# A change to a kernel

A Trainium2 kernel in Tile for eight cores. Each change is traced through the code before it is run; then its result is given, and at the end why.

## The inputs

From the reference program:

~~~python
D_MODEL = 2048
BATCH = 1
SEQ = 512
DEPTH = 1
CHUNK = 64
Q_BLOCK = 128
SB_HEADS = 8
SB_HEAD_DIM = 128
SB_WIDTH = SB_HEADS * SB_HEAD_DIM
SA_HEADS = 8
SA_HEAD_DIM = 128
SA_WIDTH = SA_HEADS * SA_HEAD_DIM
IDX_HEADS = 16
IDX_DIM = 64
TOPK_MAX = 256
RMS_EPS = 1e-6
IN_WIDTH = 4 * SB_WIDTH + 4 * SA_WIDTH + IDX_HEADS * IDX_DIM + IDX_DIM + IDX_HEADS + 2 * D_MODEL
kernel_name = "hybrid_stickbreak_dsa_gated_block"
_drawn_inputs = setup_float32
def setup_float32(seed: int = 0) -> dict:
    key = jax.random.key(0)
    ks = jax.random.split(key, 7)
    x = jax.random.normal(ks[0], (BATCH, SEQ, D_MODEL), jnp.float32)
    norm_gain = 1.0 + 0.01 * jax.random.normal(ks[1], (DEPTH, D_MODEL), jnp.float32)
    w_in = jax.random.normal(ks[2], (DEPTH, D_MODEL, IN_WIDTH), jnp.float32) * D_MODEL ** -0.5
    w_branch_sb = jax.random.normal(ks[3], (DEPTH, SB_WIDTH, D_MODEL), jnp.float32) * SB_WIDTH ** -0.5
    w_branch_sa = jax.random.normal(ks[4], (DEPTH, SA_WIDTH, D_MODEL), jnp.float32) * SA_WIDTH ** -0.5
    w_out = jax.random.normal(ks[5], (DEPTH, D_MODEL, D_MODEL), jnp.float32) * D_MODEL ** -0.5
    final_norm_gain = 1.0 + 0.01 * jax.random.normal(ks[6], (D_MODEL,), jnp.float32)
    return {"x": x, "norm_gain": norm_gain, "w_in": w_in, "w_branch_sb": w_branch_sb,
            "w_branch_sa": w_branch_sa, "w_out": w_out, "final_norm_gain": final_norm_gain}
def setup_float32(seed=0):
    import zlib
    import numpy as np
    out = dict(_drawn_inputs(seed))
    spreads = {}
    factors = {'norm_gain': 3.462, 'final_norm_gain': 5.574}
    for name, (base, spread) in spreads.items():
        noise = np.random.default_rng([zlib.crc32(name.encode()), seed]).standard_normal(out[name].shape)
        drawn = base * np.exp(spread * noise) if base else spread * noise
        out[name] = __import__('jax').numpy.asarray(drawn.astype(out[name].dtype))
    for name, factor in factors.items():
        out[name] = (out[name] * factor).astype(out[name].dtype)
    return out
def setup_inputs():
    return {k: jnp.asarray(v).astype(jnp.bfloat16) for k, v in setup_float32(0).items()}
~~~

## The kernel

This version passes the check below.

~~~python
import numpy as np
import concourse.bass as bass
from concourse import mybir
from concourse.masks import make_identity
BF = mybir.dt.bfloat16
F32 = mybir.dt.float32
ACT = mybir.ActivationFunctionType
ALU = mybir.AluOpType
AX = mybir.AxisListType
GROUPS = [list(range(8))]
NEG = -1.0e30
GONE = -3.0e38
GONE_T = -2.0e38
def input_shard_spec():
    cols = ("core_a", "core_b", "hbm")
    return {
        "x": (None, cols, None),
        "w_branch_sb": (None, None, cols),
        "w_branch_sa": (None, None, cols),
        "w_out": (None, None, cols),
        "final_norm_gain": (cols,),
    }
def kernel(tc, ins, outs):
    nc = tc.nc
    x, w_in, out = ins["x"][0], ins["w_in"][0], outs[0][0]
    P, S, D, KT = 128, 512, 2048, 16
    wv_all = w_in.rearrange("(k p) c -> p k c", p=P)
    pid_s = nc.sync.partition_id()
    slopes = np.exp2(-(np.arange(8, dtype=np.float32) + 1.0))
    cst_np = np.zeros((8, P, 4), np.float32)
    cst_np[:, :, 0] = slopes[:, None]
    cst_np[:, :, 1] = (64.0 * (np.arange(8) + 1.0))[:, None]
    cst_d = nc.inline_tensor(cst_np, name="percore")
    with tc.sbuf_pool(name="const", bufs=1) as cp, tc.sbuf_pool(name="act", bufs=1) as ap, \
            tc.sbuf_pool(name="wts", bufs=4) as wp, tc.sbuf_pool(name="tmp", bufs=2) as tp, \
            tc.psum_pool(name="mm", bufs=3) as mmp, tc.psum_pool(name="tps", bufs=2) as tpp, \
            tc.psum_pool(name="at", bufs=2) as atp, tc.psum_pool(name="acc", bufs=1) as accp:
        G_SB, G_SA = 9296, 11344
        xown = tp.tile([64, D], BF, tag="big4", name="xown")
        nc.sync.dma_start(out=xown[:], in_=x[:, :])
        gnat = cp.tile([KT, P], BF, name="gnat")
        nc.sync.dma_start(out=gnat[:], in_=ins["norm_gain"][0].rearrange("(k p) -> k p", p=P))
        w_kw = cp.tile([P, KT, 80], BF, name="w_kw")
        nc.sync.dma_start(out=w_kw[:], in_=wv_all[:, :, 9216:9296])
        def load_w(col0, stride=P, after=None):
            t = wp.tile([P, KT, P], BF, tag="w", name="w_in")
            if after is not None:
                nc.gpsimd.tensor_copy(out=t[0:1, 0, 0:1], in_=after)
            nc.sync.dma_start(out=t[:], in_=wv_all[:, :, bass.ds(pid_s * stride + col0, P)])
            return t
        w_qi = wp.tile([P, KT, P], BF, tag="w", name="w_qi")
        def load_qi(k0, k1):
            nc.sync.dma_start(out=w_qi[:, k0:k1, :], in_=wv_all[:, k0:k1, bass.ds(pid_s * P + 8192, P)])
        cst = cp.tile([P, 16], F32, name="cst")
        nc.sync.dma_start(out=cst[:, 0:4], in_=cst_d[bass.ds(pid_s, 1), :, :].rearrange("o p f -> (o p) f"))
        load_qi(0, 4)
        ident = cp.tile([P, P], BF, name="ident")
        make_identity(nc, ident[:])
        ET = mybir.EngineType
        order = tc.manual_schedule(engines={ET.PE, ET.Activation, ET.DVE})
        order.__enter__()
        early = tc.manual_schedule(engines={ET.Pool, ET.SP})
        early.__enter__()
        warm = atp.tile([P, S], F32, tag="at", name="warm")
        def warmup(n):
            for _ in range(n):
                nc.tensor.matmul(warm[:, 0:P], lhsT=ident[:], rhs=ident[:], start=True, stop=True)
        warmup(10)
        xo = cp.tile([P, KT, 64], BF, name="xo")
        xops = [tpp.tile([P, 8, P], BF, tag="tps", name="xops") for _ in range(2)]
        def x_transposes(k0, k1):
            for k in range(k0, k1):
                nc.tensor.transpose(xops[k // 8][:, k % 8, 0:64], xown[:, k * P:(k + 1) * P], ident[0:64, 0:64])
        x_transposes(0, 8)
        nc.vector.tensor_copy(out=xo[:, 0:4, :], in_=xops[0][:, 0:4, 0:64])
        nc.scalar.copy(out=w_qi[0:1, 4, 0:1], in_=xops[0][0:1, 7, 0:1])
        load_qi(4, 8)
        gps = accp.tile([P, 8, P], BF, tag="acc", name="gps")
        nc.tensor.transpose(gps[:, 0, 0:KT], gnat[:], ident[0:KT, 0:KT])
        gT = cp.tile([P, KT], F32, name="gT")
        nc.vector.tensor_copy(out=gT[:], in_=gps[:, 0, 0:KT])
        x_transposes(8, 16)
        xgf = cp.tile([P, KT, 64], F32, tag="t_w_branch_sb", name="xgf")
        xg2 = cp.tile([P, 2, KT, 64], BF, name="xg2")
        for g in range(2):
            ks = slice(8 * g, 8 * g + 8)
            nc.vector.tensor_tensor(out=xgf[:, ks], in0=xops[g][:, :, 0:64],
                                    in1=gT[:, ks].unsqueeze(2).to_broadcast([P, 8, 64]), op=ALU.mult)
            nc.scalar.copy(out=xg2[:, 0, ks], in_=xgf[:, ks])
            if g == 0:
                nc.scalar.copy(out=xo[:, 4:8, :], in_=xops[0][:, 4:8, 0:64])
                nc.scalar.copy(out=w_qi[0:1, 8, 0:1], in_=xo[0:1, 4, 0:1])
                load_qi(8, 16)
        wq2 = cp.tile([P, 2, KT, P], BF, tag="big_e", name="wq2")
        def fold_wq(c):
            for j in range(5):
                k = 4 * c + j
                if j < 4:
                    nc.vector.tensor_scalar(out=wq2[:, 0, k, :], in0=w_qi[:, k, :], scalar1=gT[:, k:k + 1],
                                            scalar2=None, op0=ALU.mult)
                if j > 0:
                    nc.vector.scalar_tensor_tensor(out=wq2[:, 1, k - 1, :], in0=w_qi[:, k - 1, :],
                                                   scalar=gT[:, k - 1:k], in1=wq2[:, 0, k - 1, :], op0=ALU.mult,
                                                   op1=ALU.subtract)
        fold_wq(0)
        nc.vector.tensor_copy(out=xo[:, 8:16, :], in_=xops[1][:, :, 0:64])
        xR = cp.tile([P, 4, 8, 4, 64], BF, tag="big_d", name="xR")
        xov = xo[:].rearrange("p (c k) f -> p c (k f)", c=4)
        with tc.collective(replica_groups=GROUPS, shared_outs=[xR[:]], sems=4, stream="x") as cc:
            def send_x(c):
                return cc.remote_dma_broadcast_einops(xR[:, c].rearrange("p r k f -> p r (k f)"), xov[:, c],
                                                      remote_sem=cc.sems[c], repeat="R p f -> S p R f")
            inc = [send_x(0), send_x(1)]
            identf = cp.tile([P, P], F32, name="identf")
            make_identity(nc, identf[:])
            onesf = cp.tile([P, P], F32, name="onesf")
            nc.gpsimd.memset(onesf[:], 1.0)
            epst = cp.tile([P, 16], F32, name="epst")
            nc.gpsimd.memset(epst[:], -0.5)
            dist = cp.tile([P, S], F32, name="dist")
            nc.gpsimd.iota(dist[:], pattern=[[-1, S]], base=384, channel_multiplier=1,
                           allow_small_or_imprecise_dtypes=True)
            kio = cp.tile([64, S], F32, name="kio")
            nc.gpsimd.iota(kio[:], pattern=[[1, S]], base=0, channel_multiplier=0, allow_small_or_imprecise_dtypes=True)
            nv = cp.tile([64, S], F32, name="nv")
            nc.gpsimd.tensor_scalar(out=nv[:], in0=kio[:], scalar1=cst[0:64, 1:2], scalar2=None, op0=ALU.is_ge)
            inc += [send_x(2), send_x(3)]
            nc.gpsimd.tensor_tensor(out=xg2[:, 1], in0=xgf[:], in1=xg2[:, 0], op=ALU.subtract)
            for c in range(4):
                cc.wait_inc(cc.sems[c], inc[c], acquire=[xR[:, c]])
        def xr(k):
            return xR[:, k // 4, :, k % 4, :]
        xT = cp.tile([P, KT, S], BF, tag="big_b", name="xT")
        def gain_x(k, eng):
            dst = xT[:, k, :].rearrange("p (r f) -> p r f", r=8)
            if eng == "v":
                nc.vector.tensor_scalar(out=dst, in0=xr(k), scalar1=gT[:, k:k + 1], scalar2=None, op0=ALU.mult)
            else:
                nc.scalar.activation(out=dst, in_=xr(k), func=ACT.Copy, scale=gT[:, k:k + 1])
        ssq_t = cp.tile([64, 16], F32, name="ssq")
        ssq = ssq_t[:, 0:1]
        sq = tp.tile([64, D], BF, tag="big4", name="sq")
        nc.scalar.activation(out=sq[:], in_=xown[:], func=ACT.Square, accum_out=ssq)
        ms_t = cp.tile([64, 16], F32, name="ms")
        ms = ms_t[:, 0:1]
        rso_t = cp.tile([64, 16], F32, name="rso")
        rso = rso_t[:, 0:1]
        dg = cp.tile([64, 64], F32, name="dg")
        fold_wq(1)
        nc.vector.tensor_scalar(out=ms, in0=ssq, scalar1=1.0 / D, scalar2=1e-6, op0=ALU.mult, op1=ALU.add)
        nc.gpsimd.tensor_tensor(out=rso, in0=ms, in1=epst[0:64, 0:1], op=ALU.pow)
        kst = ap.tile([P, 8, 2, 64], BF, name="kst")
        nc.gpsimd.memset(kst[64:128, :, 1, :], 0.0)
        w_ksb = wp.tile([P, KT, P], BF, tag="w", name="w_in")
        nc.vector.tensor_copy(out=w_ksb[0:1, 0, 0:1], in_=wq2[0:1, 1, 7, 0:1])
        nc.sync.dma_start(out=w_ksb[:], in_=wv_all[:, :, bass.ds(pid_s * P + 1024, P)])
        fold_wq(2)
        nc.vector.tensor_scalar(out=dg[:], in0=identf[0:64, 0:64], scalar1=rso, scalar2=None, op0=ALU.mult)
        gain_x(2, "v")
        gain_x(3, "v")
        fold_wq(3)
        for c in range(4):
            gain_x(4 * c, "a")
            gain_x(4 * c + 1, "a")
        bias = cp.tile([P, S], F32, name="bias")
        nc.scalar.activation(out=bias[:], in_=dist[:], func=ACT.Abs, scale=cst[:, 0:1])
        esel = cp.tile([P, P], BF, name="esel")
        nc.gpsimd.tensor_scalar(out=esel[:], in0=ident[:], scalar1=NEG, scalar2=None, op0=ALU.mult)
        ipair = cp.tile([P, 64], F32, name="ipair")
        nc.gpsimd.tensor_tensor(out=ipair[:], in0=identf[:, 0:64], in1=identf[:, 64:128], op=ALU.add)
        mneg = cp.tile([64, S], F32, name="mneg")
        nc.gpsimd.tensor_scalar(out=mneg[:], in0=nv[:], scalar1=NEG, scalar2=None, op0=ALU.mult)
        warmup(22)
        pk = atp.tile([P, S], F32, tag="at", name="pk")
        def pk_half(l):
            for k in range(KT):
                nc.tensor.matmul(pk[0:80, 0:64], lhsT=w_kw[:, k, :], rhs=xg2[:, l, k, :],
                                 start=(l == 0 and k == 0), stop=(l == 1 and k == KT - 1))
        ps_qi = mmp.tile([P, S], F32, tag="mm", name="ps_qi")
        def qi_chunk(c):
            for k in range(4 * c, 4 * c + 4):
                for l in range(2):
                    nc.tensor.matmul(ps_qi[:], lhsT=wq2[:, l, k, :], rhs=xr(k), start=(k == 0 and l == 0),
                                     stop=(k == KT - 1 and l == 1))
        qi_chunk(0)
        qi_chunk(1)
        pk_half(0)
        qi_chunk(2)
        pk_half(1)
        rown = cp.tile([P, 64], F32, name="rown")
        rps = atp.tile([P, S], F32, tag="at", name="rps")
        nc.tensor.matmul(rps[:, 0:64], lhsT=onesf[0:64, :], rhs=dg[:], start=True, stop=True)
        nc.vector.tensor_copy(out=rown[:], in_=rps[:, 0:64])
        kf = ap.tile([64, 64], F32, name="kf")
        nc.vector.tensor_tensor(out=kf[:], in0=pk[0:64, 0:64], in1=rown[0:64, :], op=ALU.mult)
        khl = ap.tile([64, 2, 64], BF, name="khl")
        nc.vector.tensor_copy(out=khl[:, 0, :], in_=kf[:])
        nc.vector.tensor_tensor(out=khl[:, 1, :], in0=kf[:], in1=khl[:, 0, :], op=ALU.subtract)
        wT = ap.tile([P, 2, 64], F32, name="wT")
        for d in range(2):
            nc.vector.tensor_copy(out=wT[64:80, d, :], in_=pk[64:80, 0:64])
        for k in (6, 7, 10, 11, 14, 15):
            gain_x(k, "v")
        qi_chunk(3)
        qhl = ap.tile([P, 2, S], BF, name="qhl")
        nc.scalar.copy(out=qhl[:, 0, :], in_=ps_qi[:])
        nc.vector.tensor_tensor(out=qhl[:, 1, :], in0=ps_qi[:], in1=qhl[:, 0, :], op=ALU.subtract)
        rbc4 = cp.tile([P, 8, 64], F32, name="rbc4")
        rbc = rbc4[:].rearrange("p r f -> p (r f)")
        qst = ap.tile([P, 8, 2, 64], BF, name="qst")
        xresT = cp.tile([P, 2, 8, 64], BF, name="xresT")
        with tc.collective(replica_groups=GROUPS, shared_outs=[qst[:], kst[:], rbc4[:], xresT[:]], sems=4,
                           stream="idx") as cc:
            i3 = cc.remote_dma_broadcast_einops(rbc4[:], rown[:], remote_sem=cc.sems[2], repeat="R p f -> S p R f")
            i1 = cc.remote_dma_broadcast_einops(kst[64:128, :, 0, :], khl[:, 0, :], remote_sem=cc.sems[0],
                                                repeat="R p f -> S p R f")
            i1 += cc.remote_dma_broadcast_einops(kst[0:64], khl[:], remote_sem=cc.sems[0],
                                                 repeat="R p l f -> S p R l f")
            i2 = 0
            for l in range(2):
                for h in range(2):
                    i2 += cc.remote_dma_broadcast_einops(
                        qst[l * 64:(l + 1) * 64, :, h, :],
                        qhl[h * 64:(h + 1) * 64, l, :].rearrange("p (s f) -> p s f", s=8),
                        remote_sem=cc.sems[1], rearrange="R p S f -> S p R f")
            cc.wait_inc(cc.sems[0], i1, acquire=[kst[:]])
            cc.wait_inc(cc.sems[1], i2, acquire=[qst[:]])
            cc.wait_inc(cc.sems[2], i3, acquire=[rbc4[:]])
            i4 = sum(cc.remote_dma_broadcast_einops(xresT[:, j], xo[:].rearrange("p (s j) f -> p j s f", s=8)[:, j],
                                                    remote_sem=cc.sems[3], rearrange="R p S f -> S p R f")
                     for j in range(2))
            cc.wait_inc(cc.sems[3], i4, acquire=[xresT[:]])
        early.__exit__(None, None, None)
        gate_mark = qhl[0:1, 1, 0:1]
        w_qsb = load_w(0, after=gate_mark)
        w_v = cp.tile([P, KT, 2, P], BF, tag="big_c", name="w_v")
        nc.gpsimd.tensor_copy(out=w_v[0:1, 0, 0, 0:1], in_=gate_mark)
        nc.sync.dma_start(out=w_v[:, :, 0, :], in_=wv_all[:, :, bass.ds(pid_s * P + 2048, P)])
        nc.gpsimd.tensor_copy(out=w_v[0:1, 0, 1, 0:1], in_=gate_mark)
        nc.sync.dma_start(out=w_v[:, :, 1, :], in_=wv_all[:, :, bass.ds(pid_s * P + 6144, P)])
        w_zsb = load_w(3072, after=gate_mark)
        w_ksa = load_w(5120, after=gate_mark)
        w_qsa = load_w(4096)
        w_zsa = load_w(7168)
        wg = [load_w((G_SB if i < 2 else G_SA) + (i % 2) * P, stride=256) for i in range(4)]
        clock = [0.0]
        deferred = []
        def defer(us, fn):
            deferred.append((clock[0] + us, len(deferred), fn))
        def run_deferred():
            while True:
                due = sorted([d for d in deferred if d[0] <= clock[0]])
                if not due:
                    return
                deferred.remove(due[0])
                due[0][2]()
        def scaled(ps, out_ap, scale=1.0):
            raw = tp.tile([P, S], F32, tag="raw", name="raw")
            nc.scalar.activation(out=raw[:], in_=ps[:], func=ACT.Copy, scale=scale)
            nc.gpsimd.tensor_tensor(out=out_ap, in0=raw[:], in1=rbc, op=ALU.mult)
        def proj(w, name, done):
            ps = mmp.tile([P, S], F32, tag="mm", name="ps_" + name)
            for k in range(KT):
                nc.tensor.matmul(ps[:], lhsT=w[:, k, :], rhs=xT[:, k, :], start=(k == 0), stop=(k == KT - 1))
                yield 0.262
            done(ps)
        HS = 128.0 ** -0.5
        res = {}
        def qk(w, name, scale):
            t = ap.tile([P, S], BF, name=name)
            res[name] = t
            return proj(w, name, lambda ps: scaled(ps, t[:], scale))
        def zproj(w, name):
            t = ap.tile([P, S], F32, name=name)
            res[name] = t
            def done(ps):
                zt = tp.tile([P, S], F32, tag="e0", name="zt")
                scaled(ps, zt[:])
                def act():
                    th = tp.tile([P, S], F32, tag="zth", name="zth")
                    nc.scalar.activation(out=th[:], in_=zt[:], func=ACT.Tanh, scale=0.5)
                    nc.gpsimd.tensor_tensor(out=th[:], in0=th[:], in1=zt[:], op=ALU.mult)
                    nc.gpsimd.tensor_tensor(out=t[:], in0=th[:], in1=zt[:], op=ALU.add)
                defer(2.0, act)
            return proj(w, name, done)
        gts = [ap.tile([P, 2, S], F32, name="gt%d" % b) for b in range(2)]
        def gate(i):
            t = gts[i // 2][:, i % 2, :]
            def done(ps):
                nc.vector.tensor_tensor(out=t, in0=ps[:], in1=rbc, op=ALU.mult)
                defer(1.5, lambda: nc.scalar.activation(out=t, in_=t, func=ACT.Tanh, scale=0.5))
            return proj(wg[i], "g%d" % i, done)
        v = ap.tile([P, 4, 2, P], BF, name="v")
        rstd = cp.tile([P, 16], F32, name="rstd")
        def vproj():
            for tp2 in range(2):
                ps = mmp.tile([P, 2, 256], F32, tag="mm", name="ps_v")
                for tt in range(2):
                    t = tp2 * 2 + tt
                    for k in range(KT):
                        nc.tensor.matmul(ps[:, tt, :], lhsT=xT[:, k, t * P:(t + 1) * P],
                                         rhs=w_v[:, k, :, :].rearrange("p a b -> p (a b)"),
                                         start=(k == 0), stop=(k == KT - 1))
                        yield 0.131
                for tt in range(2):
                    t = tp2 * 2 + tt
                    nc.scalar.activation(out=v[:, t, :, :].rearrange("p a b -> p (a b)"), in_=ps[:, tt, :],
                                         func=ACT.Copy, scale=rstd[:, t:t + 1])
        queue = [qk(w_ksb, "k_sb", 1.0), qk(w_qsb, "q_sb", HS), vproj(), zproj(w_zsb, "z_sb"),
                 qk(w_ksa, "k_sa", 1.0), qk(w_qsa, "q_sa", HS), zproj(w_zsa, "z_sa"),
                 gate(0), gate(1), gate(2), gate(3)]
        queue_left = [len(queue)]
        def fill(us):
            end = clock[0] + us
            while clock[0] < end - 0.01:
                if not queue:
                    clock[0] = end
                    run_deferred()
                    return
                try:
                    clock[0] += next(queue[0])
                except StopIteration:
                    queue.pop(0)
                run_deferred()
        def fill_until(n):
            while len(queue) > n:
                try:
                    clock[0] += next(queue[0])
                except StopIteration:
                    queue.pop(0)
                run_deferred()
        fill(2.6)
        wtp = atp.tile([P, S], F32, tag="at", name="wtp")
        nc.tensor.transpose(wtp[:, 0:16], wT[64:80, :, :].rearrange("p a b -> p (a b)"), identf[64:80, 64:80])
        wsel = ap.tile([P, 8], F32, name="wsel")
        wtv = wtp[:, 0:16].rearrange("p (j h) -> p j h", h=2)
        nc.vector.tensor_copy(out=wsel[0:64, :], in_=wtv[0:64, :, 0])
        nc.vector.tensor_copy(out=wsel[64:128, :], in_=wtv[64:128, :, 1])
        accs = ap.tile([P, S], F32, name="accs")
        for j in range(8):
            dp = atp.tile([P, S], F32, tag="at", name="dp")
            lq = qst[:, j, :, :].rearrange("p a b -> p (a b)")
            nc.tensor.matmul(dp[:], lhsT=lq, rhs=kst[:, :, 0, :], start=True, stop=False)
            nc.tensor.matmul(dp[:], lhsT=lq, rhs=kst[:, :, 1, :], start=False, stop=True)
            rl = tp.tile([P, S], F32, tag="rl", name="rl")
            nc.scalar.activation(out=rl[:], in_=dp[:], func=ACT.Relu)
            if j == 0:
                nc.vector.tensor_scalar(out=accs[:], in0=rl[:], scalar1=wsel[:, 0:1], scalar2=None, op0=ALU.mult)
            else:
                nc.vector.scalar_tensor_tensor(out=accs[:], in0=rl[:], scalar=wsel[:, j:j + 1], in1=accs[:],
                                               op0=ALU.mult, op1=ALU.add)
            fill(0.2)
        fill(0.8)
        sps = accp.tile([64, S], F32, tag="acc", name="sps")
        nc.tensor.matmul(sps[:], lhsT=ipair[:], rhs=accs[:], start=True, stop=True)
        for t in range(4):
            rsc = tp.tile([P, P], F32, tag="rsc", name="rsc")
            nc.vector.tensor_tensor_reduce(out=rsc[:], in0=rbc[:, t * P:(t + 1) * P], in1=identf[:], scale=1.0,
                                           scalar=0.0, op0=ALU.mult, op1=ALU.add, accum_out=rstd[:, t:t + 1])
        work = ap.tile([64, S], F32, name="work")
        nc.vector.tensor_tensor(out=work[:], in0=sps[:], in1=mneg[:], op=ALU.add)
        def topk_round():
            m8 = tp.tile([64, 8], F32, tag="m8", name="m8")
            nc.vector.max(out=m8[:], in_=work[:])
            nc.vector.match_replace(out=work[:], in_to_replace=m8[:], in_values=work[:], imm_value=GONE)
        osb = accp.tile([P, S], F32, tag="acc", name="osb")
        wts = {}
        def pv_transpose(pt, t, eng):
            tps = tpp.tile([P, 4, P], BF, tag="tps", name="ptps")
            for kb in range(t + 1):
                nc.tensor.transpose(tps[:, kb, :], pt[:, kb * P:(kb + 1) * P], ident[:])
            pT = tp.tile([P, 4, P], BF, tag="pT", name="pT")
            if eng == "a":
                nc.scalar.copy(out=pT[:, 0:t + 1, :], in_=tps[:, 0:t + 1, :])
            else:
                nc.vector.tensor_copy(out=pT[:, 0:t + 1, :], in_=tps[:, 0:t + 1, :])
            return pT
        def pv(pT, t, b, ops):
            for kb in range(t + 1):
                nc.tensor.matmul(ops[:, t * P:(t + 1) * P], lhsT=v[:, kb, b, :], rhs=pT[:, kb, :], start=(kb == 0),
                                 stop=(kb == t))
        def sb_first(t):
            n = (t + 1) * P
            zp = atp.tile([P, S], F32, tag="at", name="zp")
            nc.tensor.matmul(zp[:, 0:n], lhsT=res["q_sb"][:, t * P:(t + 1) * P], rhs=res["k_sb"][:, 0:n], start=True,
                             stop=True)
            kp = tp.tile([P, S], F32, tag="kp", name="kp")
            nc.scalar.activation(out=kp[:, 0:n], in_=zp[:, 0:n], func=ACT.Sigmoid, scale=-1.0)
            sg = tp.tile([P, S], F32, tag="sg", name="sg")
            nc.scalar.activation(out=sg[:, 0:n], in_=zp[:, 0:n], func=ACT.Sigmoid)
            for m, other in ((kp, 1.0), (sg, 0.0)):
                nc.gpsimd.affine_select(out=m[:, n - P:n], in_=m[:, n - P:n], pattern=[[-1, P]],
                                        compare_op=ALU.is_gt, fill=other, base=0, channel_multiplier=1)
            wts[t] = (kp, sg)
        def sb_scan(t):
            n = (t + 1) * P
            kp, sg = wts[t]
            af = tp.tile([P, S], F32, tag="af", name="af")
            nc.gpsimd.memset(af[:, n - 1:n], 1.0)
            nc.vector.tensor_tensor_scan(out=af[:, 0:n - 1][:, ::-1], data0=kp[:, 1:n][:, ::-1],
                                         data1=kp[:, 1:n][:, ::-1], initial=1.0, op0=ALU.mult, op1=ALU.bypass)
            wt = tp.tile([P, S], BF, tag="wt", name="wt")
            nc.gpsimd.tensor_tensor(out=wt[:, 0:n], in0=sg[:, 0:n], in1=af[:, 0:n], op=ALU.mult)
            wts[t] = wt
        def sb_last(t):
            pT = pv_transpose(wts[t], t, "a")
            fill(0.8)
            pv(pT, t, 0, osb)
        gob = cp.tile([P, 2, 8, S], BF, tag="big_d", name="gob")
        gosb, gosa = gob[:, 0], gob[:, 1]
        def sb_send():
            go_sb = ap.tile([P, S], BF, name="go_sb")
            nc.vector.scalar_tensor_tensor(out=go_sb[:], in0=osb[:], scalar=0.25, in1=res["z_sb"][:], op0=ALU.mult,
                                           op1=ALU.mult)
            with tc.collective(replica_groups=GROUPS, shared_outs=[gosb], sems=1, stream="osb") as cc:
                i1 = cc.remote_dma_broadcast_einops(gosb, go_sb[:], remote_sem=cc.sems[0], repeat="R p f -> S p R f")
                cc.wait_inc(cc.sems[0], i1, acquire=[gosb])
        def exp_table():
            dummy = tp.tile([1, 16], F32, tag="dummy", name="dummy")
            nc.scalar.activation(out=dummy[:], in_=epst[0:1, :], func=ACT.Exp)
        plan = {4: [(sb_first, 0)], 5: [(sb_first, 1)], 6: [(sb_scan, 0), (sb_scan, 1), (sb_first, 2)],
                7: [(sb_last, 0)], 8: [(sb_scan, 2), (sb_first, 3), (sb_last, 1)], 10: [(sb_scan, 3), (sb_last, 2)],
                13: [(sb_last, 3)], 15: [(exp_table,)]}
        for i in range(16):
            topk_round()
            fill(1.5)
            for f, *args in plan.get(i, []):
                f(*args)
        msk = ap.tile([64, S], BF, name="msk")
        nc.vector.scalar_tensor_tensor(out=msk[:], in0=work[:], scalar=GONE_T, in1=nv[:], op0=ALU.is_gt, op1=ALU.max)
        mk = cp.tile([P, 9, S], BF, tag="big_e", name="mk")
        with tc.collective(replica_groups=GROUPS, shared_outs=[mk[:]], sems=1, stream="mask") as cc:
            i1 = cc.remote_dma_broadcast_einops(mk[0:64, 1:9, :], msk[:], remote_sem=cc.sems[0],
                                                repeat="R p f -> S p R f")
            i1 += cc.remote_dma_broadcast_einops(mk[64:128, 0:8, :], msk[:], remote_sem=cc.sems[0],
                                                 repeat="R p f -> S p R f")
            cc.wait_inc(cc.sems[0], i1, acquire=[mk[:]])
        sb_send()
        wb = []
        for nm in ("w_branch_sb", "w_branch_sa"):
            t = cp.tile([P, 8, 256], BF, tag="t_" + nm, name=nm)
            nc.gpsimd.tensor_copy(out=t[0:1, 0, 0:1], in_=gate_mark)
            nc.sync.dma_start(out=t[:], in_=ins[nm][0].rearrange("(k p) c -> p k c", p=P))
            wb.append(t)
        wo = cp.tile([P, KT, 256], BF, tag="big_c", name="wo")
        nc.sync.dma_start(out=wo[:], in_=ins["w_out"][0].rearrange("(k p) c -> p k c", p=P))
        fg = cp.tile([P, 256], BF, name="fg")
        nc.gpsimd.tensor_copy(out=fg[0:1, 0:1], in_=gate_mark)
        nc.sync.dma_start(out=fg[:], in_=ins["final_norm_gain"][:].partition_broadcast(P))
        fill(3.0)
        mrall = cp.tile([P, 4, 8, 2, P], BF, tag="big_a", name="mrall")
        for h in range(4):
            nc.vector.tensor_copy(out=mrall[0:1, h, 0, 0, 0:1], in_=msk[0:1, 0:1])
        osa = accp.tile([P, S], F32, tag="acc", name="osa")
        sa = {}
        def sa_logits(t):
            n = (t + 1) * P
            lp = atp.tile([P, S], F32, tag="at", name="lp")
            nc.tensor.matmul(lp[:, 0:n], lhsT=res["q_sa"][:, t * P:(t + 1) * P], rhs=res["k_sa"][:, 0:n], start=True,
                             stop=False)
            nc.tensor.matmul(lp[:, 0:n], lhsT=esel[:], rhs=mk[:, 2 * t + 1, 0:n], start=False, stop=True)
            lg = tp.tile([P, S], F32, tag="af", name="lg")
            mxt = tp.tile([P, 1], F32, tag="mxt", name="mxt")
            nc.vector.tensor_tensor_reduce(out=lg[:, 0:n], in0=lp[:, 0:n], in1=bias[:, 384 - P * t:384 - P * t + n],
                                           scale=1.0, scalar=GONE, op0=ALU.subtract, op1=ALU.max, accum_out=mxt[:])
            nmx = tp.tile([P, 1], F32, tag="nmx", name="nmx")
            nc.vector.tensor_scalar(out=nmx[:], in0=mxt[:], scalar1=-1.0, scalar2=None, op0=ALU.mult)
            pe = tp.tile([P, S], BF, tag="pe", name="pe")
            sm = tp.tile([P, 1], F32, tag="sm", name="sm")
            nc.scalar.activation(out=pe[:, 0:n], in_=lg[:, 0:n], func=ACT.Exp, bias=nmx[:], accum_out=sm[:])
            sa[t] = (pe, sm)
        def sa_norm(t):
            n = (t + 1) * P
            pe, sm = sa[t]
            rs = tp.tile([P, 1], F32, tag="rs", name="rs")
            nc.vector.reciprocal(out=rs[:], in_=sm[:])
            p2 = tp.tile([P, S], BF, tag="p2", name="p2")
            nc.vector.tensor_scalar(out=p2[:, 0:n], in0=pe[:, 0:n], scalar1=rs[:], scalar2=None, op0=ALU.mult)
            sa[t] = p2
        sa_logits(0)
        sa_logits(1)
        fill(1.6)
        sa_norm(0)
        sa_logits(2)
        sa_norm(1)
        pT0 = pv_transpose(sa[0], 0, "v")
        fill(0.5)
        sa_logits(3)
        pT1 = pv_transpose(sa[1], 1, "v")
        pv(pT0, 0, 1, osa)
        sa_norm(2)
        fill(1.0)
        pv(pT1, 1, 1, osa)
        pT2 = pv_transpose(sa[2], 2, "v")
        sa_norm(3)
        fill(1.0)
        pv(pT2, 2, 1, osa)
        pT3 = pv_transpose(sa[3], 3, "v")
        fill(0.8)
        pv(pT3, 3, 1, osa)
        go_sa = ap.tile([P, S], BF, name="go_sa")
        nc.vector.scalar_tensor_tensor(out=go_sa[:], in0=osa[:], scalar=0.25, in1=res["z_sa"][:], op0=ALU.mult,
                                       op1=ALU.mult)
        with tc.collective(replica_groups=GROUPS, shared_outs=[gosa], sems=1, stream="osa") as cc:
            i1 = cc.remote_dma_broadcast_einops(gosa, go_sa[:], remote_sem=cc.sems[0], repeat="R p f -> S p R f")
            cc.wait_inc(cc.sems[0], i1, acquire=[gosa])
        fill_until(0)
        fill(5.0)
        parts = {}
        def branch(b, q):
            ts = slice(q * P, (q + 1) * P)
            ps = mmp.tile([P, S], F32, tag="mm", name="ps_y")
            pv2 = ps[:, 0:256].rearrange("p (d f) -> p d f", d=2)
            for dt in range(2):
                for r in range(8):
                    nc.tensor.matmul(pv2[:, dt, :], lhsT=wb[b][:, r, dt * P:(dt + 1) * P], rhs=gob[:, b, r, ts],
                                     start=(r == 0), stop=(r == 7))
            t1 = tp.tile([P, 2, P], F32, tag="t%d" % b, name="t%d" % b, bufs=3 if b == 0 else 2)
            nc.vector.scalar_tensor_tensor(out=t1[:], in0=gts[b][:, :, ts], scalar=1.0, in1=pv2, op0=ALU.add,
                                           op1=ALU.mult)
            parts[b, q] = t1
        def mix(q):
            mx = ap.tile([P, 2, P], BF, name="mx%d" % q)
            nc.vector.tensor_tensor(out=mx[:], in0=parts[0, q][:], in1=parts[1, q][:], op=ALU.add)
            mr = mrall[:, q]
            with tc.collective(replica_groups=GROUPS, shared_outs=[mr], sems=1, stream="mx%d" % q) as cc:
                i1 = cc.remote_dma_broadcast_einops(mr.rearrange("p r a b -> p r (a b)"),
                                                    mx[:].rearrange("p a b -> p (a b)"), remote_sem=cc.sems[0],
                                                    repeat="R p f -> S p R f")
                cc.wait_inc(cc.sems[0], i1, acquire=[mr])
        frall = cp.tile([P, 4, 8, 129], F32, tag="big_b", name="frall")
        outs_t = {}
        def out_tile(t):
            mr = mrall[:, t]
            ps = mmp.tile([P, S], F32, tag="mm", name="ps_o")
            po = ps[:, 0:256]
            for k in range(KT):
                nc.tensor.matmul(po, lhsT=mr[:, k // 2, k % 2, :], rhs=wo[:, k, :], start=(k == 0),
                                 stop=(k == KT - 1))
                if k in (4, 5):
                    nc.tensor.matmul(ps[:, (k - 4) * P:(k - 3) * P], lhsT=xresT[:, k - 4, 2 * t:2 * t + 2, :].rearrange("p r f -> p (r f)"),
                                     rhs=ident[:], start=False, stop=False)
            st = ap.tile([P, 129], F32, name="st%d" % t)
            outs_t[t] = (po, st)
        def out_evac(t):
            po, st = outs_t[t]
            sqo = tp.tile([P, 256], BF, tag="sqo", name="sqo")
            nc.scalar.activation(out=sqo[:], in_=po, func=ACT.Square, accum_out=st[:, 128:129])
            nc.vector.scalar_tensor_tensor(out=st[:].bitcast(BF)[:, 0:256], in0=po, scalar=D ** 0.5, in1=fg[:],
                                           op0=ALU.mult, op1=ALU.mult)
            fr = frall[:, t]
            with tc.collective(replica_groups=GROUPS, shared_outs=[fr], sems=1, stream="f%d" % t) as cc:
                i1 = cc.remote_dma_broadcast_einops(fr, st[:], remote_sem=cc.sems[0], repeat="R p f -> S p R f")
                cc.wait_inc(cc.sems[0], i1, acquire=[fr])
        eps8 = cp.tile([P, 16], F32, name="eps8")
        nc.gpsimd.memset(eps8[:], D * 1e-6 / 8)
        ros = {}
        def finish_stat(t):
            fr = frall[:, t]
            so = tp.tile([P, 1], F32, tag="so", name="so")
            s8 = tp.tile([P, 8], F32, tag="s8", name="s8")
            nc.vector.tensor_tensor_reduce(out=s8[:], in0=fr[:, :, 128], in1=eps8[:, 0:8], scale=1.0, scalar=0.0,
                                           op0=ALU.add, op1=ALU.add, accum_out=so[:])
            ros[t] = tp.tile([P, 1], F32, tag="ro", name="ro")
            nc.gpsimd.tensor_tensor(out=ros[t][:], in0=so[:], in1=epst[:, 0:1], op=ALU.pow)
        def finish_scale(t):
            ro = ros[t]
            ot = wp.tile([P, 8, 256], BF, tag="w", name="ot")
            frb = frall[:, t].bitcast(BF)
            for lo, mid, hi in (((0, 5, 8),) if t < 3 else ((0, 3, 4), (4, 6, 8))):
                nc.vector.tensor_scalar(out=ot[:, lo:mid], in0=frb[:, lo:mid, 0:256], scalar1=ro[:], scalar2=None,
                                        op0=ALU.mult)
                nc.scalar.activation(out=ot[:, mid:hi], in_=frb[:, mid:hi, 0:256], func=ACT.Copy, scale=ro[:])
                nc.sync.dma_start(out=out[t * P:(t + 1) * P, lo * 256:hi * 256],
                                  in_=ot[:, lo:hi].rearrange("p a b -> p (a b)"))
        for q in range(3):
            branch(0, q)
            branch(1, q)
            mix(q)
        out_tile(0)
        out_evac(0)
        branch(0, 3)
        branch(1, 3)
        mix(3)
        finish_stat(0)
        finish_scale(0)
        out_tile(1)
        out_evac(1)
        out_tile(2)
        out_evac(2)
        finish_stat(1)
        out_tile(3)
        out_evac(3)
        finish_scale(1)
        finish_stat(2)
        finish_scale(2)
        finish_stat(3)
        finish_scale(3)
        order.__exit__(None, None, None)
~~~

## The check

Each version is built for the chip and then run in the instruction-level simulator with its race detector on. The run must end, and the outputs must be finite and agree with the reference within bounds. A version can fail by a data race, a semaphore race, a deadlock, NaN or inf, wrong values, a read of memory that it has not written, or a refusal by the build. The simulator fills memory that was never written with NaN and refuses most reads of bytes that still belong to an earlier tile. Tile gives a tile its slot at its first write; tiles of one tag take their slots in the order in which the code first writes them, while other ready work may be reordered; a deadlock over slots is found when the kernel is built.

## Change 1, to the kernel above

~~~diff
--- before.py
+++ after.py
@@ -1,7 +1,9 @@
 import numpy as np
 import concourse.bass as bass
 from concourse import mybir
+from concourse.libnrt import PhysicalAddress, get_dma_mask_from_physical
 from concourse.masks import make_identity
+from concourse.replica_groups import logical_to_physical_core_id
 BF = mybir.dt.bfloat16
 F32 = mybir.dt.float32
 ACT = mybir.ActivationFunctionType
@@ -550,8 +552,18 @@
                                            op0=ALU.mult, op1=ALU.mult)
             fr = frall[:, t]
             with tc.collective(replica_groups=GROUPS, shared_outs=[fr], sems=1, stream="f%d" % t) as cc:
-                i1 = cc.remote_dma_broadcast_einops(fr, st[:], remote_sem=cc.sems[0], repeat="R p f -> S p R f")
-                cc.wait_inc(cc.sems[0], i1, acquire=[fr])
+                for arm in tc.SwitchCoreId([ET.Pool], n=128):
+                    me = arm.logical % 8
+                    root = logical_to_physical_core_id(arm.logical - me, arm.node_id_4, trn_type="TRN2")
+                    pa = PhysicalAddress.from_phys(root, node_id=arm.node_id_4)
+                    mask = get_dma_mask_from_physical(int(arm) % 128, root)
+                    cc.remote_dma(fr[:, me], st[:], remote_sem=cc.sems[0], pid=pa.pnc, routing_id=pa.rid,
+                                  dma_engine_mask=mask)
+                    if me == 0:
+                        senders = [logical_to_physical_core_id(arm.logical + r, arm.node_id_4, trn_type="TRN2")
+                                   for r in range(8)]
+                        total = sum(bin(get_dma_mask_from_physical(p, root)).count("1") for p in senders)
+                        cc.wait_inc(cc.sems[0], total, acquire=[fr])
         eps8 = cp.tile([P, 16], F32, name="eps8")
         nc.gpsimd.memset(eps8[:], D * 1e-6 / 8)
         ros = {}
~~~

### Trace

1. Hunk by hunk.
 - Imports: `PhysicalAddress`, `get_dma_mask_from_physical`, `logical_to_physical_core_id` are added. No buffer is touched.
 - `out_evac(t)`: the line `cc.remote_dma_broadcast_einops(fr, st[:], ...)` and its `wait_inc` go. In their place a Pool switch over 128 core ids issues one `cc.remote_dma(fr[:, me], st[:], ...)` per core, addressed to `root`, and only the arm with `me == 0` runs `cc.wait_inc(cc.sems[0], total, acquire=[fr])`. It touches `frall` (tag `big_b`), the tiles `st0` to `st3`, and one semaphore per stream `f0` to `f3`.

2. The new names. `ET` is set by `ET = mybir.EngineType`, ahead of every call to `out_evac`, so the closure finds it. The three imported names come from modules whose source is left out; their signatures cannot be checked here. `nc`, `cc`, `fr` and `st` are the old ones. Nothing undefined shows in the printed lines.

3. Shapes and operands of the send. `frall` is `[P, 4, 8, 129]` F32, `fr = frall[:, t]` is `[128, 8, 129]`, so `fr[:, me]` is `[128, 129]`, equal to `st[:]`, which is `[128, 129]` F32. The data runs are 516 bytes on 128 partitions. Both ends are SBUF and dim 0 carries the partitions, as the Trainium skill's page on SBUF asks. No dtype cast. The operands close.

4. Destination by core. For logical core 0, `me = 0` and `root` is the physical id of logical `0 - 0 = 0`. For logical 3, `me = 3`, `root` is that of logical 0. For logical 7, `me = 7`, again logical 0. For logical 8, `me = 0` and the root is logical 8, another group's root. With eight cores running, eight copies go out per `t`, and all eight land in core 0's `frall[:, t, 0..7]`. In the removed line, `repeat="R p f -> S p R f"` put each core's `st` into slot r of every receiver: 64 landings per `t`, now eight.

5. Does core 0 wait for enough? `total` adds the set bits of `get_dma_mask_from_physical(p, root)` for the eight senders, and each sender uses the mask computed from its own id and the same root. With one increment per participating engine the two sums agree, each sender's term once. How `remote_dma` counts increments is left out, so the unit cannot be settled; the construction is consistent on its face. The DMA page of the Trainium skill says a semaphore is fit to act on only when the full count has arrived, and `total` is formed as that full count. Each `t` has its own collective and stream, so no `f0` increment is meant for the `f1` wait. On core 0 no fault is found here.

6. Can core 0's old data be overwritten too early? `frall` takes the `big_b` slot that `xT` held. The collective still lists `shared_outs=[fr]`, and the last read of `xT` is in the projections, drained by `fill_until(0)` before `out_tile(0)`. The handshake inside `tc.collective` is not printed. The change leaves that list as it was, and the writes on core 0 remain a subset of the former ones.

7. The source side. `st` is a distinct `ap` tile per `t` by name (`st%d`), written by the ACT `accum_out` into column 128 and by the DVE through `bitcast(BF)[:, 0:256]`, that is columns 0 to 127. No later code writes `st0` again, so a copy still in flight meets no overwrite.

8. Question: who writes `frall` on cores 1 to 7? The removed waits: one `wait_inc` per core per `t`, which on every core covered eight incoming slots. Now on core 5, `t = 0`, the Pool arm with `me = 5` sends `st0` to core 0's slot 5 and ends: no wait, no acquire. Searching the kernel for other writers of `frall`: `fr = frall[:, t]` in `out_evac`, and reads in `finish_stat` and `frb = frall[:, t].bitcast(BF)` in `finish_scale`. There is no memset and no local copy. Core 5's own `st0` does not reach its own `fr` either, since `pid=pa.pnc` names the root. So no byte of `frall` is written on core 5.

9. Question: is the consumer restricted to core 0 as well? `finish_stat(0)` is called without any switch: `nc.vector.tensor_tensor_reduce(... in0=fr[:, :, 128], in1=eps8[:, 0:8] ...)`. All eight cores run it. `finish_scale(0)` follows and reads `frb[:, lo:mid, 0:256]` and `frb[:, mid:hi, 0:256]`, together all eight slots, then each core stores `out[t * P:(t + 1) * P, ...]`. Nothing guards these for `me != 0`.

10. What lies in those bytes on core 5? `xT` is `[P, 16, 512]` BF: 16 * 512 * 2 = 16384 bytes per partition. `frall` is 4 * 8 * 129 * 4 = 16512 bytes per partition, in the same one-buffer tag. For `t = 0`, slot 0, column 128 is at byte 512, slot 7 at 7 * 516 + 512 = 4124: all inside the old `xT` data. For a middle trip, `t = 1` starts at 4128, still `xT`. For `t = 3`, slot 7 ends at byte 16512, so the last 128 bytes lie past `xT` and were never written through either tile. The reads thus find bytes of an earlier tile, and at the end unwritten ones. Finding: on seven of eight cores the first read of `fr` is of data that no instruction wrote for that tile.

11. Could a declared `shared_outs=[fr]` hide this? It can give the scheduler a write to order against, and so pass the build, but it moves no bytes into core 5's SBUF. A run-time check of bytes still meets the stale `xT`. If nothing refused, `so` would be a sum of activation bits and the output of cores 1 to 7 would be wrong.

12. Deadlock check. Cores 1 to 7 wait for nothing at `f0`, core 0 waits for eight sends that each core issues unconditionally in its arm. No cycle appears. A race on cores 1 to 7 is not in view either: there is no remote write there for the read to collide with.

13. Weighing. The missing data on cores 1 to 7 is certain on every schedule, and is met first at `finish_stat(0)`. Behind it stand wrong values or NaN in the outputs of those cores, and, less likely, a refusal by the build over the switch or the one-sided wait, whose rules are left out. The forecast is a read of memory still holding the earlier tile.

Verdict before the run: it reads memory that it has not written, or goes out of bounds (chance of passing: 8 in 100).

### Result

The version read memory that it had not written, or went out of bounds.

~~~text
concourse.bass_interp.WorkerFailure: Worker process crashed during simulation: 3 (exit code 1), 4 (exit code 1), 5 (exit code 1), 6 (exit code 1), 7 (exit code 1), 8 (exit code 1)
Worker 3 raised RuntimeError: Attempt to read data for sbuf tensor frall_1063 (id: 168) accessed memory that's potentially conflicting with
- xT_223 (line 135, id: 24)
(The other workers' errors are in this exception's `raised`, and on stderr.)
~~~

## Trying a fix

Steps 8 to 10 found this: worker 3 reads `frall_1063` where `xT_223`'s bytes still stand, since only `root` receives slots. Each arm must push to all eight peers and announce its own receiver's total; a root-only consumer would leave seven cores' `out` unwritten.

~~~diff
--- before.py
+++ after.py
@@ -555,14 +555,13 @@
                 for arm in tc.SwitchCoreId([ET.Pool], n=128):
                     me = arm.logical % 8
-                    root = logical_to_physical_core_id(arm.logical - me, arm.node_id_4, trn_type="TRN2")
-                    pa = PhysicalAddress.from_phys(root, node_id=arm.node_id_4)
-                    mask = get_dma_mask_from_physical(int(arm) % 128, root)
-                    cc.remote_dma(fr[:, me], st[:], remote_sem=cc.sems[0], pid=pa.pnc, routing_id=pa.rid,
-                                  dma_engine_mask=mask)
-                    if me == 0:
-                        senders = [logical_to_physical_core_id(arm.logical + r, arm.node_id_4, trn_type="TRN2")
-                                   for r in range(8)]
-                        total = sum(bin(get_dma_mask_from_physical(p, root)).count("1") for p in senders)
-                        cc.wait_inc(cc.sems[0], total, acquire=[fr])
+                    peers = [logical_to_physical_core_id(arm.logical - me + r, arm.node_id_4, trn_type="TRN2")
+                             for r in range(8)]
+                    for peer in peers:
+                        pa = PhysicalAddress.from_phys(peer, node_id=arm.node_id_4)
+                        mask = get_dma_mask_from_physical(int(arm) % 128, peer)
+                        cc.remote_dma(fr[:, me], st[:], remote_sem=cc.sems[0], pid=pa.pnc, routing_id=pa.rid,
+                                      dma_engine_mask=mask)
+                    total = sum(bin(get_dma_mask_from_physical(p, peers[me])).count("1") for p in peers)
+                    cc.wait_inc(cc.sems[0], total, acquire=[fr])
         eps8 = cp.tile([P, 16], F32, name="eps8")
         nc.gpsimd.memset(eps8[:], D * 1e-6 / 8)
~~~

Each core now receives slots 0 to 7 of `fr`, 64 landings per `t`, and every arm announces the mask bits of its eight senders, so `finish_stat` and `finish_scale` read written bytes everywhere. The new risk is eight sends per arm; should totals differ between arms, the join pads them. The unit of the count, one increment per mask bit, was never confirmed by the first run and remains the main doubt. Chance of passing: 70 in 100.

The patched version passed the check.

The pass confirms that eight pushes per arm and a total for each receiver close the fault; the patched version was not run on a chip. It cures the fault: every core's `frall` gets real data. "Each arm must push to all eight peers" is too strong: `root` could gather and then forward all eight slots. The patch gives up the change's eight landings per `t` for 64. The sends and the totals were not tested separately.

## Why change 1 failed

Nothing but a delivery writes `frall`, and the removed `repeat="R p f -> S p R f"` made one for every slot on every core; that protected the unguarded reads. The message names that read: `frall_1063` was read where `xT_223`'s bytes still stood. Neither `cc.wait_inc`, which declares a count, nor the join's padding moves data.

On a chip (not run) core 0 would get its eight slots, and the others would compute from stale bytes, without an error by this route.

The trace in hindsight. The forecast was right. Steps 8, 9 and 10 decided it, and the byte counts of step 10 hold.

Step 12 is false in "Cores 1 to 7 wait for nothing at `f0`": a dependent after the join waits for the largest announced count, and the join pads the other arms up to it. No deadlock follows either way.

Steps 2, 5, 6 and 11 rested partly on left-out lines. The patched version's pass settles the imported names and supports one increment per mask bit, the unit that step 5 left open.

To carry over. When a broadcast to all cores becomes a send to one root, list every later read of the receive buffer that still runs on all cores, and find who writes those bytes on the cores that no longer receive.
